# A change to a kernel

A Trainium2 kernel in raw Bass. Each change is traced through the code before it is run; then its result is given, and at the end why.

## The inputs

From the reference program:

~~~python
D_MODEL = 1024
BATCH = 1
SEQ = 512
DEPTH = 1
N_META = 16
BLOCK = 128
WINDOW = 128
PAD_FRONT = BLOCK - N_META
ATTN_HEADS = 8
ATTN_KV_HEADS = 2
HEAD_DIM = 64
ROPE_THETA = 10000.0
ATTN_Q_W = ATTN_HEADS * HEAD_DIM
ATTN_KV_W = ATTN_KV_HEADS * HEAD_DIM
GLA_HEADS = 4
GLA_KEY_DIM = 64
GLA_VAL_DIM = 128
GLA_K_W = GLA_HEADS * GLA_KEY_DIM
GLA_V_W = GLA_HEADS * GLA_VAL_DIM
GLA_GATE_RANK = 16
GLA_GATE_NORM = 16.0
GLA_CHUNK = 64
N_GROUPS = 4
EXPERTS_PER_GROUP = 8
EXPERT_TOP_K = 2
EXPERT_FF = 256
NORM_EPS = 1e-6
MASK_VALUE = -1e30
IN_WIDTHS = (ATTN_Q_W, ATTN_KV_W, ATTN_KV_W,
             GLA_K_W, GLA_K_W, GLA_V_W, GLA_V_W,
             GLA_GATE_RANK,
             D_MODEL, D_MODEL)
IN_TOTAL = sum(IN_WIDTHS)
kernel_name = "hybrid_swa_sink_gla_hmoe_meta"
_drawn_inputs = setup_inputs
def setup_inputs(seed: int = 0) -> dict:
    key = jax.random.key(seed)
    ks = jax.random.split(key, 20)
    f32 = jnp.float32
    def nrm(k, shape, scale):
        return jax.random.normal(k, shape, f32) * scale
    L = DEPTH
    E = EXPERTS_PER_GROUP
    return {
        "x": nrm(ks[0], (BATCH, SEQ, D_MODEL), 1.0),
        "meta_tokens": nrm(ks[1], (N_META, D_MODEL), 1.0),
        "norm1_w": 1.0 + nrm(ks[2], (L, D_MODEL), 0.02),
        "w_in": nrm(ks[3], (L, D_MODEL, IN_TOTAL), D_MODEL ** -0.5),
        "q_norm_w": 1.0 + nrm(ks[4], (L, HEAD_DIM), 0.02),
        "k_norm_w": 1.0 + nrm(ks[5], (L, HEAD_DIM), 0.02),
        "attn_sinks": nrm(ks[6], (L, ATTN_HEADS), 0.5),
        "gla_gate_up": nrm(ks[7], (L, GLA_GATE_RANK, GLA_K_W), GLA_GATE_RANK ** -0.5),
        "gla_gate_bias": nrm(ks[8], (L, GLA_K_W), 0.02),
        "gla_norm_w": 1.0 + nrm(ks[9], (L, GLA_VAL_DIM), 0.02),
        "w_attn_branch": nrm(ks[10], (L, ATTN_Q_W, D_MODEL), ATTN_Q_W ** -0.5),
        "w_gla_branch": nrm(ks[11], (L, GLA_V_W, D_MODEL), GLA_V_W ** -0.5),
        "w_out": nrm(ks[12], (L, D_MODEL, D_MODEL), D_MODEL ** -0.5),
        "norm2_w": 1.0 + nrm(ks[13], (L, D_MODEL), 0.02),
        "router_group": nrm(ks[14], (L, D_MODEL, N_GROUPS), D_MODEL ** -0.5),
        "router_expert": nrm(ks[15], (L, N_GROUPS, D_MODEL, E), D_MODEL ** -0.5),
        "expert_w_gate": nrm(ks[16], (L, N_GROUPS, E, D_MODEL, EXPERT_FF), D_MODEL ** -0.5),
        "expert_w_up": nrm(ks[17], (L, N_GROUPS, E, D_MODEL, EXPERT_FF), D_MODEL ** -0.5),
        "expert_w_down": nrm(ks[18], (L, N_GROUPS, E, EXPERT_FF, D_MODEL), EXPERT_FF ** -0.5),
    }
def setup_inputs(seed=0):
    import zlib
    import numpy as np
    out = dict(_drawn_inputs(seed))
    spreads = {}
    factors = {'q_norm_w': 8.0,
     'k_norm_w': 7.59,
     'attn_sinks': 8.0,
     'gla_gate_bias': 7.129,
     'gla_norm_w': 3.216,
     'norm2_w': 2.89}
    for name, (base, spread) in spreads.items():
        noise = np.random.default_rng([zlib.crc32(name.encode()), seed]).standard_normal(out[name].shape)
        drawn = base * np.exp(spread * noise) if base else spread * noise
        out[name] = __import__('jax').numpy.asarray(drawn.astype(out[name].dtype))
    for name, factor in factors.items():
        out[name] = (out[name] * factor).astype(out[name].dtype)
    return out
~~~

## The kernel

This version passes the check below. Parts that the changes do not touch are left out, as marked.

~~~python
from contextlib import ExitStack
import numpy as np
import concourse.bass as bass
from concourse import mybir
F32 = mybir.dt.float32
F32R = mybir.dt.float32r
BF16 = mybir.dt.bfloat16
U32 = mybir.dt.uint32
I32 = mybir.dt.int32
ALU = mybir.AluOpType
ACT = mybir.ActivationFunctionType
AX = mybir.AxisListType
D = 1024
T = 512
P = 128
NB = T // P
KT = D // P
NM = 16
XC = NM + T
HQ, HKV, DH = 8, 2, 64
GH, GK, GV = 4, 64, 128
GC = 64
NCH = T // GC
RANK = 16
NG, EPG, FF = 4, 8, 256
NE = NG * EPG
EPS = 1e-6
SCALE = DH ** -0.5
NEG = -1e30
CW = 256
SLOT = 64
PAIRS = NE // 2
BODIES = PAIRS // 2
RING = 5
ZERO_AT = 6
ROW_BODIES = (4, 5)
ROW_GROUP = 2
STAGES = 3
ADDED = BODIES - len(ROW_BODIES)
PART = 32
PARTS = (0, 2, 3, 5)
PACK = PART + NM
GU_BANK = (0, 1)
H_BANK = 5
FIRST_H_BANKS = (3, 7)
DOWN_BANKS = ((4, 5), (6, 7))
ROWS_BANKS = (0, 1, 3, 2)
W_BANK = 2
SCATTER_BANKS = (4, 7, 5, 6)
LATE_BANKS = (4, 7, 0, 6)
LAST_BANKS = (0, 1, 2, 3, 4, 5, 6, 7)
PICK_BANKS = (1, 2, 3, 5)
TOTAL_BANK = 0
QA, KA, QG, KG, VG, RG, GD, GA, GG = 0, 512, 768, 1024, 1280, 1792, 2304, 2320, 3344
LOGITS = 2 * NG + NE
WO = 22
KW = P + NM
CST = {}
_o = 0
for _n, _w in (("ident", 128), ("mask", 288), ("cc", NB * DH), ("ss", NB * DH), ("ccm", DH), ("ssm", DH),
               ("slots", SLOT), ("pad", LOGITS), ("att_mask", 128), ("tok", NB + 1), ("copies", 128), ("own_head", HQ)):
    CST[_n] = (_o, _o + _w)
    _o += _w
NCST = _o
def shape_tables():
    c = np.zeros((P, NCST + T), np.float32)
    c[:, NCST:] = np.arange(T, dtype=np.float32) - 2 * T
    def put(name, value):
        a, b = CST[name]
        c[:value.shape[0], a:b] = value.reshape(value.shape[0], -1)
    i, j = np.arange(P)[:, None], np.arange(P)[None, :]
    put("ident", np.eye(P, dtype=np.float32))
    prev = np.where(j > i, 0.0, NEG)
# ... lines 74 to 77 left out
    def angles(pos):
        a = pos.astype(np.float32)[..., None] * inv
        return (np.concatenate([np.cos(a), np.cos(a)], -1), np.concatenate([-np.sin(a), np.sin(a)], -1))
    cc, ss = angles(NM + np.arange(T).reshape(NB, P).T)
# ... lines 82 to 86 left out
    put("slots", np.tile(np.arange(1, SLOT + 1, dtype=np.float32), (P, 1)))
# ... lines 88 to 91 left out
    put("tok", np.concatenate([np.tile(np.arange(NB, dtype=np.float32) * P - 2 * T, (P, 1)), i.astype(np.float32)], 1))
    put("copies", (np.arange(NM)[:, None] == j % NM).astype(np.float32))
    heads = np.arange(HQ)[None, :]
    put("own_head", (i // NM == 2 * (heads % 4) + heads // 4).astype(np.float32))
    return c
class Banks:
    def __init__(self, tiles, full, free, families):
        self.tiles, self.full, self.free, self.families = tiles, full, free, families
        self.uses = [0] * len(tiles)
        self.turn = {f: 0 for f in families}
        self.where = {}
    def take(self, pe, family, name):
        ring = self.families[family]
        b = ring[self.turn[family] % len(ring)]
        self.turn[family] += 1
        if self.uses[b]:
            pe.wait_ge(self.free[b], self.uses[b])
        self.uses[b] += 1
        self.where[name] = (b, self.uses[b])
        return self.tiles[b]
    def done(self, name):
        return self.full[self.where[name][0]]
    def filled(self, name):
        b, n = self.where[name]
        return self.full[b], n
    def get(self, name):
        return self.tiles[self.where[name][0]]
    def read(self, name):
        return self.free[self.where[name][0]]
    def emptied(self, name):
        b, n = self.where[name]
        return self.free[b], n
def weight_chunks():
    out = [("gd", GD, RANK, KT), ("qg", QG, CW, KT), ("kg", KG, CW, KT), ("vg", VG, CW, KT), ("vg", VG + CW, CW, KT),
           ("kva", KA, CW, KT), ("qa", QA, CW, KT), ("qa", QA + CW, CW, KT), ("rg", RG, CW, KT), ("rg", RG + CW, CW, KT)]
    for q in range(4):
        out += [("ga", GA + q * CW, CW, KT), ("gg", GG + q * CW, CW, KT)]
    for half in range(2):
        out += [("wg", half * 512, 512, 4), ("wa", half * 512, 512, 4)]
    out += [("wo", q * CW, CW, KT) for q in range(4)]
    return out
CHUNKS = weight_chunks()
NCHUNK = len(CHUNKS)
EARLY_DMAS = 2
CONST_DMAS = 18
def split_buffer(c):
    return c % 2 if c < WO else (2, 3, 0, 1)[c - WO]
def last_unit(c):
    kind = CHUNKS[c][0]
    if kind in ("gd", "kg", "vg", "kva"):
        return ("unit", c, "m")
    return ("unit", c, 1 if kind in ("qg", "ga", "gg") else 3)
# ... lines 144 to 165 left out
    def product(n):
        b, i = pairs[n]
        return [("PV", b, i)] + ([("onorm", b)] if i == 3 else [])
# ... lines 169 to 205 left out
SCHEDULE = schedule()
HI_ORDER = [step[1] for step in SCHEDULE if step[0] in ("prep", "hi")]
LO_ORDER = [step[1] for step in SCHEDULE if step[0] in ("prep", "lo")]
RG_ORDER = [step[1:] for step in SCHEDULE if step[0] == "unit" and CHUNKS[step[1]][0] == "rg"]
def layer_kernel(nc, x, meta_tokens, norm1_w, w_in, q_norm_w, k_norm_w, attn_sinks, gla_gate_up, gla_gate_bias,
                 gla_norm_w, w_attn_branch, w_gla_branch, w_out, norm2_w, router_rows, norm2_rows,
                 expert_w_gate, expert_w_up, expert_w_down, table, triangle, rows_hbm, out):
    with ExitStack() as ctx:
        def sb(name, shape, dt=F32):
            return ctx.enter_context(nc.sbuf_tensor(name, shape, dt))
        def sem(name):
            return ctx.enter_context(nc.semaphore(name))
        h = sb("h", [P, NB, D])
        cst = sb("cst", [P, NCST])
# ... lines 220 to 233 left out
        def C(name, rows=P):
            a, b = CST[name]
            return cst[0:rows, a:b]
# ... lines 237 to 241 left out
        def at(name, offset, shape, dt=F32):
            size = int(np.prod(shape[1:])) * 4
            assert offset + size <= arena_size, (name, offset, size, arena_size)
            return nc.alloc_sbuf_tensor_at(name, shape, dt, offset=arena_start + offset)
# ... lines 246 to 251 left out
        G = 82 * K1
# ... lines 253 to 278 left out
        Q = G + 64 * K1 + 256
# ... lines 280 to 282 left out
        Y = Q + 8 * K1
# ... lines 284 to 296 left out
        def more(name, shape, dt=F32):
            t = at(name, place[0], shape, dt)
            place[0] += (int(np.prod(shape[1:])) * (2 if dt == BF16 else 4) + 31) // 32 * 32
            return t
# ... lines 301 to 327 left out
        WE = arena_size - 96 * K1
# ... lines 329 to 331 left out
        group = more("group", [P, NB, 4, NG])
# ... lines 333 to 338 left out
        n_round = more("n_round", [P, 12])
        rounds_i = more("rounds_i", [P, 1], I32)
# ... lines 341 to 344 left out
        y_no = more("y_no", [P, PAIRS], U32)
        back_no = more("back_no", [P, 2, NB], U32)
        flags = logits[:, :, 0:NE]
        spare = C("mask")
        y_name = spare[:, 0:PAIRS]
        row_name = spare[:, PAIRS:2 * PAIRS]
        back_name = spare[:, 2 * PAIRS:2 * PAIRS + 3 * NB].rearrange("p (c b) -> p c b", b=NB)
        member = spare[:, 2 * PAIRS + 3 * NB:2 * PAIRS + 4 * NB]
        last_round = spare[:, 2 * PAIRS + 4 * NB:2 * PAIRS + 4 * NB + 1]
# ... lines 354 to 368 left out
        y_hbm = nc.dram_tensor("y_hbm", (2 * T, D), F32, kind="Internal").ap()
# ... lines 370 to 376 left out
        def view(t, rows, groups):
            return t[0:rows, 0:groups * DH].rearrange("p (g d) -> p g d", d=DH)
        tiles = [ctx.enter_context(nc.psum_tensor(f"bank{i}", [P, 512], F32)) for i in range(8)]
# ... lines 380 to 425 left out
        s_pe = sem("tensor_chain")
        s_dve = sem("vector_chain")
        s_act = sem("scalar_chain")
        s_pool = sem("gpsimd_chain")
# ... lines 430 to 439 left out
        s_choice = sem("experts_chosen")
        s_rounds = sem("rounds_known")
        s_rank = sem("ranks_moved")
        s_rowhi = sem("rows_hi")
# ... lines 444 to 447 left out
        def sem2(name):
            return [sem(f"{name}{i}") for i in range(2)]
# ... lines 450 to 475 left out
        def w_source(c):
            kind, c0, n, kt = CHUNKS[c]
            if kind == "wa":
                return w_attn_branch[0, :, c0:c0 + n].rearrange("(k p) n -> p k n", p=P)
            if kind == "wg":
                return w_gla_branch[0, :, c0:c0 + n].rearrange("(k p) n -> p k n", p=P)
            if kind == "wo":
                return w_out[0, :, c0:c0 + n].rearrange("(k p) n -> p k n", p=P)
            return w_in[0, :, c0:c0 + n].rearrange("(p k) n -> p k n", k=KT)
        def w_view(t, c):
            kind, c0, n, kt = CHUNKS[c]
            return t[:, 0:kt * n].rearrange("p (k n) -> p k n", k=kt)
        def split(t, c, own):
            return own if c == 0 else w_view(t[split_buffer(c)], c)
        def raw_view(c):
            if c in (WO, WO + 1):
                return w_view(wo_raw[c - WO], c)
            return w_view(wraw[c % 2], c)
        def hi_count(c):
            return HI_ORDER.index(c) + 1
        def lo_count(c):
            return LO_ORDER.index(c) + 1
        def by_block(t):
            return t.rearrange("p (b t) -> p b t", b=NB)
        def by_chunk(b):
            return h[:, b, :].rearrange("p (c k) -> p k c", k=KT)
        def q_heads(b, g):
            return q_tok[:, b, :].rearrange("p (i g d) -> p g i d", g=2, d=DH)[:, g, :, :]
        def keys(b):
            return (max(b - 1, 0) * KW, KW + P if b else KW)
        def head_before(n, k):
            m = n - k
            return (m // 8, m % 8 // 2, m % 2)
        def chain(eng, s):
            count = [0]
            def link(ins):
                count[0] += 1
                ins.then_inc(s, 1)
                eng.wait_ge(s, count[0])
            return link
        def chunks_of(t):
            return t[:, :, :].rearrange("p j (c t) -> p (j c) t", t=GC)
        q0, k0 = q_norm_w[0, :], k_norm_w[0, :]
        hh = DH // 2
        consts = [(cst[:, 0:P], table[:, 0:P]), (norm1_1[:, :], norm1_w), (cst[:, P:], table[:, P:NCST]),
                  (norm1[:, :], norm1_w[0].rearrange("(p k) -> p k", k=KT)),
                  (norm2[:, :], norm2_w[0].rearrange("(p k) -> p k", k=KT)),
                  (qk_w[:, 0, :], q0.partition_broadcast(P)),
                  (qk_w[:, 1, 0:hh], q0[hh:DH].partition_broadcast(P)),
                  (qk_w[:, 1, hh:DH], q0[0:hh].partition_broadcast(P)),
# ... lines 526 to 532 left out
                  (k_tok[:, 0, :], triangle)]
        assert len(consts) == CONST_DMAS
        def slots(j, s):
            c = 32 * (j % 2) + 16 * s
            return tiles[W_BANK][:, c:c + 10]
        def ring_loads(n, e):
            return 32 * (n * len(range(e % RING, NE, RING)) + e // RING + 1)
        def direct(r, i):
            return r * ADDED + sum(1 for k in range(i) if k not in ROW_BODIES)
        def scatter_bank(i, u):
            if i + 1 == BODIES:
                return tiles[LAST_BANKS[u]]
            return tiles[LATE_BANKS[u % 4] if i + 2 == BODIES else SCATTER_BANKS[u % 4]]
        def hidden_bank(s, i):
            if i == 0:
                return tiles[FIRST_H_BANKS[s]][:, 0:2 * P]
            return tiles[H_BANK][:, s * 2 * P:(s + 1) * 2 * P]
        block = ctx.enter_context(nc.Block())
        @block.tensor
        def _(pe):
            def mm3(ps, lhi, llo, rhi, rlo, kt):
                for k in range(kt):
                    nc.tensor.matmul(ps, lhi(k), rhi(k), start=(k == 0), stop=False)
                    nc.tensor.matmul(ps, lhi(k), rlo(k), start=False, stop=False)
                    last = nc.tensor.matmul(ps, llo(k), rhi(k), start=False, stop=(k == kt - 1))
                return last
            def mm_packed(ps, packed, rhi, rlo):
                for k in range(KT):
                    nc.tensor.matmul(ps, packed[:, k, :], rhi(k), start=(k == 0), stop=False)
                    last = nc.tensor.matmul(ps, packed[:, k, :], rlo(k), start=False, stop=(k == KT - 1))
                return last
            link = chain(pe, s_pe)
            def cols(t, a, b):
                return lambda k: t[:, k, a:b]
            def tokens(t, b):
                return lambda k: t[:, b, k, :]
# ... lines 569 to 785 left out
                        nc.tensor.matmul(ps[:, 0:width], q, k, start=True, stop=True).then_inc(banks.done(("S", b, i, j)), 1)
# ... lines 787 to 889 left out
            def oh(j, s, b):
                return onehot[j % 2][:, b, s * P:(s + 1) * P]
            def slot_matmul(s, j, a, z):
                for b in range(NB):
                    last = nc.tensor.matmul(slots(j, s)[:, a:z], oh(j, s, b), info[:, b, 2 * j + s, a:z],
                                            start=(b == 0), stop=(b == NB - 1))
                return last
            pe.wait_ge(banks.free[DOWN_BANKS[1][0]], banks.uses[DOWN_BANKS[1][0]])
            pe.wait_ge(s_rounds, 1)
            rounds = pe.value_load(rounds_i[0:1, 0:1], min_val=1, max_val=T // SLOT)
            with pe.Fori(0, rounds) as r:
                def slot_values(j):
                    for s in range(2):
                        pe.wait_ge(s_oh[s], r * BODIES + j + 1)
                        slot_matmul(s, j, 0, 10).then_inc(s_tkm[s], 1)
                def row_transposes(j, sides=(0, 1)):
                    for s in sides:
                        pe.wait_ge(s_xg[s], 16 * (r * BODIES + j))
                        for half in range(2):
                            g = 2 * s + half
                            if j == BODIES:
                                pe.wait_ge(s_add[ROWS_BANKS[g]], direct(r, BODIES) * 2)
                            for k in range(4):
                                c = (4 * half + k) * P
                                last = nc.tensor.transpose(tiles[ROWS_BANKS[g]][:, k * P:(k + 1) * P], xg[:, s, c:c + P], ident)
                            last.then_inc(s_xt[g], 1)
                def expert_gate_up(i, s, part):
                    for k in range(4 * part, 4 * part + 4):
                        for j in range(2):
                            last = nc.tensor.matmul(tiles[GU_BANK[s]][j * SLOT:(j + 1) * SLOT, :].rearrange("p (f n) -> p f n", f=2),
                                                    xgT[:, k, s * P + j * SLOT:s * P + (j + 1) * SLOT],
                                                    w_ring[(4 * i + 2 * s + j) % RING][:, :, k * FF:(k + 1) * FF],
                                                    start=(k == 0), stop=(k == KT - 1))
                    return last
                def hidden_transposes(s, i):
                    for f in range(2):
                        last = nc.tensor.transpose(hidden_bank(s, i)[:, f * P:(f + 1) * P], hg[s][:, f:FF:2], ident)
                    last.then_inc(s_hTm[s], 1)
                def expert_down(s, half):
                    for f in range(2):
                        for j in range(2):
                            last = nc.tensor.matmul(tiles[DOWN_BANKS[s][half]][j * SLOT:(j + 1) * SLOT, :],
                                                    hT[s][:, f, j * SLOT:(j + 1) * SLOT],
                                                    wd[s][j][:, f, half * 512:(half + 1) * 512],
                                                    start=(f == 0), stop=(f == 1))
                    return last
                def last_scatter(i, n):
                    def add_rows(u, s):
                        b, half = u // 2, u % 2
                        for part in (y_hi, y_lo):
                            last = nc.tensor.matmul(tiles[LAST_BANKS[u]][:, :], onehotT[i % 2][s][:, b, :],
                                                    part[s][:, half * 512:(half + 1) * 512], start=(s == 0 and part is y_hi),
                                                    stop=(s == 1 and part is y_lo))
                        if s == 1:
                            last.then_inc(s_sc[u % 4], 1)
# ... lines 945 to 968 left out
                def hidden(i, n, sides=(0, 1)):
                    for s in sides:
                        pe.wait_ge(s_hg[s], n + 1)
                        hidden_transposes(s, i)
                def down(i, n):
                    for s in range(2) if i else ():
                        pe.wait_ge(s_hT[s], n + 1)
                    for s in range(2):
                        pe.wait_ge(s_hT[s], n + 1)
                        pe.wait_ge(s_add[s], 2 * direct(r, i) + 1)
                        pe.wait_ge(s_add[s + 2], 2 * direct(r, i) + 1)
                        if i - 1 in ROW_BODIES:
                            pe.wait_ge(s_yhi[s], 2 * n)
                        pe.wait_ge(s_wd[s], 32 * n + 32)
                        expert_down(s, 0)
                        expert_down(s, 1).then_inc(s_down[s], 1)
# ... lines 985 to 1060 left out
        def _(sp):
            def load_w(c):
                if c in (WO, WO + 1):
                    sp.wait_ge(*banks.filled(("oT", NB - 1)))
                    sp.dma_start(raw_view(c), w_source(c)).then_inc(s_wo[c - WO], 16)
                    return
                if c >= 2:
                    sp.wait_ge(s_lo, lo_count(c - 4 if c > WO else c - 2))
                sp.dma_start(raw_view(c), w_source(c)).then_inc(s_w[c % 2], 16)
# ... lines 1070 to 1087 left out
            def rows_of(w, e, **by):
                return w[0].rearrange("g e a n -> (g e) a n")[e, :, :].rearrange(by.pop("as_"), **by)
            def load_gate(e, both=True):
                sp.dma_start(w_ring[e % RING][:, 0, :].rearrange("p (k n) -> p k n", k=KT),
                             rows_of(expert_w_gate, e, as_="(p k) n -> p k n", p=P)).then_inc(s_ring[e % RING], 16)
                if both:
                    load_up(e)
            def load_up(e):
                sp.dma_start(w_ring[e % RING][:, 1, :].rearrange("p (k n) -> p k n", k=KT),
                             rows_of(expert_w_up, e, as_="(p k) n -> p k n", p=P)).then_inc(s_ring[e % RING], 16)
            def load_down(pair, slots=(0, 1)):
                for j in slots:
                    sp.dma_start(wd[pair % 2][j][:, :, :],
                                 rows_of(expert_w_down, 2 * pair + j, as_="(p k) n -> p k n", p=P)).then_inc(s_wd[pair % 2], 16)
            def pair_next(pair):
                return [e for e in (2 * pair + RING, 2 * pair + RING + 1) if e < NE]
            def next_gate_up(pair, n, between=()):
                sp.wait_ge(s_gu[pair % 2], n + pair // 2 + 1)
                for e in pair_next(pair):
                    load_gate(e)
                    for done in between:
                        next_down(done, n)
                    between = ()
            def next_down(pair, n):
                sp.wait_ge(s_down[pair % 2], n + pair // 2 + 1)
                load_down(pair + 2)
# ... lines 1114 to 1132 left out
            def store_rows(b):
                sp.wait_ge(s_xs_loc[b], 1)
                sp.dma_start(rows_hbm[b * P:(b + 1) * P, :], xs[b % 2][:, :]).then_inc(s_xsd[b], 16)
# ... lines 1136 to 1152 left out
            rest_of_round(0)
            sp.wait_ge(s_rounds, 1)
            rounds = sp.value_load(rounds_i[0:1, 0:1], min_val=1, max_val=T // SLOT)
            with sp.If(rounds > 1):
# ... lines 1157 to 1171 left out
        def _(act):
# ... lines 1173 to 1176 left out
            def squares(src, rows, width):
                if norms[0]:
                    act.wait_ge(s_mean2, norms[0])
                norms[0] += 1
                nc.scalar.activation(n_sq[0:rows, 0:width], src, ACT.Square).then_inc(s_square, 1)
            def scaled_rows(b):
                if b >= 2:
                    act.wait_ge(s_xsd[b - 2], 16)
                act.wait_ge(s_r2, b + 1)
                nc.scalar.activation(xs[b % 2][:, :].rearrange("p (k c) -> p c k", k=KT),
                                     h[:, b, :].rearrange("p (c k) -> p c k", k=KT), ACT.Copy,
                                     scale=b1[:, b, 5:6]).then_inc(s_xs_loc[b], 1)
            def exps(b):
                act.wait_ge(s_rdiff, b + 1)
                nc.scalar.activation(group[:, b, 3, :], logits[:, b, 0:NG], ACT.Exp, scale=b1[:, b, 5:6], bias=b1[:, b, 6:7],
                                     accum_out=b1[:, b, 8:9]).then_inc(s_rexp, 1)
                nc.scalar.activation(b1[:, b, 9:10], b1[:, b, 7:8], ACT.Exp, scale=b1[:, b, 5:6]).then_inc(s_rexp, 1)
# ... lines 1194 to 1402 left out
            act.wait_ge(s_rexp, 2 * NB)
            nc.scalar.activation(group[:, NB - 1, 3, 0:1], b1[:, NB - 1, 9:10], ACT.Silu)
            act.wait_ge(s_rounds, 1)
            rounds = act.value_load(rounds_i[0:1, 0:1], min_val=1, max_val=T // SLOT)
            with act.Fori(0, rounds) as r:
                def hidden_out(s, i, n):
                    act.wait_ge(s_hTm[1 if i else s], n + 1)
                    nc.scalar.activation(hT[s][:, :, :].rearrange("p f t -> p (f t)"),
                                         hidden_bank(s, i), ACT.Copy).then_inc(s_hT[s], 1)
                def high_rows(i, n):
                    rows = y_rows[ROW_BODIES.index(i)] if i in ROW_BODIES else y_hi
                    if i - 1 == ROW_BODIES[-1]:
                        act.wait_ge(s_ysc, (r + 1) * (32 * len(ROW_BODIES)))
                    for s in range(2):
                        act.wait_ge(s_down[s], n + 1)
                        for half in range(2):
                            nc.scalar.activation(rows[s][:, half * 512:(half + 1) * 512],
                                                 tiles[DOWN_BANKS[s][half]][:, :], ACT.Copy).then_inc(s_yhi[s], 1)
# ... lines 1421 to 1426 left out
                        nc.scalar.activation(hs[s][:, :], tiles[GU_BANK[s]][:, 0:FF], ACT.Silu).then_inc(s_silu[s], 1)
                    if 2 <= i < BODIES - 1:
                        high_rows(i - 1, n - 1)
                    for s in range(2):
                        hidden_out(s, i, n)
                    if i == 0 or i + 1 == BODIES:
                        high_rows(i, n)
                for g in (1, 3):
                    act.wait_ge(s_xt[g], (r + 1) * BODIES + 1)
                    for k in range(4, KT):
                        last = nc.scalar.activation(xgT[:, k, g // 2 * P:(g // 2 + 1) * P],
                                                    tiles[ROWS_BANKS[g]][:, (k - 4) * P:(k - 3) * P], ACT.Copy, scale=norm2[:, k:k + 1])
                    last.then_inc(s_xgT[g], 1)
        @block.vector
        def _(dve):
            link = chain(dve, s_dve)
            norms = [0]
            def norm_mean(src, rows, groups, width):
                norms[0] += 1
                c0 = 8 * (norms[0] % 2)
                mean = stat[0:rows, c0:c0 + groups]
                dve.wait_ge(s_square, norms[0])
                if norms[0] > 2:
                    dve.wait_ge(s_norm, norms[0] - 2)
                link(nc.vector.tensor_reduce(mean, src, AX.X, ALU.add))
                nc.vector.tensor_scalar(mean, mean, 1.0 / width, EPS,
                                        ALU.mult, ALU.add).then_inc(s_mean2, 1)
            nc.vector.memset(stat[:, :], 1.0).then_inc(s_set, 1)
            nc.vector.memset(ones[:, :].bitcast(F32), 1.0).then_inc(s_ones, 1)
            for t in (gdp, xpm):
                nc.vector.memset(t[:, :, NM:PART].bitcast(F32), 0.0).then_inc(s_ones, 1)
            nc.vector.memset(minus_half[:, :], -0.5).then_inc(s_set, 1)
            def tt(o, a, b, op):
                return link(nc.vector.tensor_tensor(o, a, b, op))
            def bc(t, shape, axis=2):
                return t.unsqueeze(axis).to_broadcast(shape)
            def first_of(n, limit, hits, count, out):
                link(nc.vector.tensor_tensor_scan(count, ones[:, 0:n].bitcast(F32), hits, 0.0, ALU.mult, ALU.add))
                link(nc.vector.scalar_tensor_tensor(out, count, limit, hits, ALU.is_le, ALU.mult))
            def weigh(b):
                dve.wait_ge(s_rexp, 2 * b + 2)
# ... lines 1468 to 1474 left out
                link(nc.vector.tensor_tensor_scan(flags[:, b, :], ones[:, 0:NE].bitcast(F32), chosen[:, b, :].bitcast(F32), 0.0,
                                                  ALU.mult, ALU.add))
                link(nc.vector.tensor_scalar(info[:, b, :, 8:10], flags[:, b, :].rearrange("p (r j) -> p r j", j=2), 1.5, None,
                                             ALU.is_gt))
                parts = info[:, b, :, 2:8].rearrange("p r (j t) -> p r j t", t=3)
# ... lines 1480 to 1484 left out
            def row_number(j, m, s):
                dve.wait_ge(s_seen[s], m + 1)
                for k in range(2):
                    dve.wait_ge(s_tkm[k], m + 1)
                p = 2 * j + s
                nc.vector.tensor_scalar(row_name[:, p:p + 1], slots(j, s)[:, 0:1], slots(j, s)[:, 1:2], None, ALU.add).then_inc(s_block[s], 1)
                dve.wait_ge(s_block[s], m + 1)
                nc.vector.tensor_scalar(row_no[:, p:p + 1], row_name[:, p:p + 1], 2.0 * T, None, ALU.add).then_inc(s_idx[s], 1)
            for step in SCHEDULE:
                kind = step[0]
# ... lines 1495 to 1526 left out
                elif kind == "xm" and step[1] == 0:
# ... lines 1528 to 1530 left out
                    dve.wait_ge(s_rstd, NB + 1)
                    nc.vector.tensor_scalar(xm[:, :], xm[:, :], rstd[0:NM, NB:NB + 1], None, ALU.mult).then_inc(s_xr, 1)
                elif kind == "xm":
                    dve.wait_ge(s_const, (CONST_DMAS - EARLY_DMAS) * 16)
# ... lines 1535 to 1585 left out
                elif kind == "z":
                    dve.wait_ge(s_const, (CONST_DMAS - EARLY_DMAS) * 16)
                    nc.vector.tensor_scalar(nsinks[:, :], sinks[:, :], -1.0, None, ALU.mult).then_inc(s_set, 1)
                    for j in range(2):
                        dve.wait_ge(*banks.filled(("z", j)))
# ... lines 1591 to 1733 left out
                elif kind == "route":
# ... lines 1735 to 1745 left out
                    link(nc.vector.max(out=group_max[:, b, :], in_=logits[:, b, 0:2 * NG]))
                    link(nc.vector.tensor_scalar(group[:, b, 0, :], gl, group_max[:, b, 0:1], None, ALU.is_equal))
                    first_of(NG, 1.0, group[:, b, 0, :], group[:, b, 1, :], group[:, b, 2, :])
                    link(nc.vector.tensor_scalar(group[:, b, 0, :], group[:, b, 2, :], 2.0e38, -1.0e38, ALU.mult, ALU.add))
                    tt(in_group[:, b, :].rearrange("p (g e) -> p g e", g=NG), el, bc(group[:, b, 0, :], [P, NG, EPG]), ALU.min)
                    link(nc.vector.max(out=best[:, b, :], in_=in_group[:, b, :]))
                    link(nc.vector.tensor_scalar(e_tmp[:, b, :], in_group[:, b, :], best[:, b, 1:2], None, ALU.is_equal))
                    link(nc.vector.tensor_scalar(b1[:, b, 6:7], best[:, b, 0:1], best[:, b, 1:2], 1.0, ALU.is_equal, ALU.add))
                    first_of(NE, b1[:, b, 6:7], e_tmp[:, b, :], rank[:, b, :], second[:, b, :])
                    nc.vector.scalar_tensor_tensor(chosen[:, b, :], in_group[:, b, :], best[:, b, 1:2], second[:, b, :],
# ... lines 1756 to 1762 left out
                elif kind == "pick":
# ... lines 1764 to 1774 left out
                    nc.vector.tensor_tensor(onehot_r[:, b, :].rearrange("p (e t) -> p e t", e=4),
                                            C("slots").unsqueeze(1).to_broadcast(full), bc(rank[:, b, 0:4], full),
                                            ALU.is_equal).then_inc(s_ohr, 1)
                elif kind == "rowlo":
                    b = step[1]
                    dve.wait_ge(s_rowhi, b + 1)
                    nc.vector.scalar_tensor_tensor(mlo[:, b, :, :], by_chunk(b), b1[:, b, 5:6], mhi[:, b, :, :].bitcast(F32),
                                                   ALU.mult, ALU.subtract).then_inc(s_rowlo, 1)
            def build_onehot(j, s):
                full = [P, NB, 2, SLOT]
                nc.vector.tensor_tensor(onehot[j % 2][:, :, s * P:(s + 1) * P].rearrange("p b (e t) -> p b e t", e=2),
                                        C("slots").unsqueeze(1).unsqueeze(1).to_broadcast(full),
                                        rank[:, :, 4 * j + 2 * s:4 * j + 2 * s + 2].unsqueeze(3).to_broadcast(full),
                                        ALU.is_equal).then_inc(s_oh[s], 1)
            dve.wait_ge(s_ranked, NB + 1)
            link(nc.vector.tensor_reduce(n_round[:, 0:1], tiles[TOTAL_BANK][:, 0:NE], AX.X, ALU.max))
            link(nc.vector.tensor_scalar(n_round[:, 4:4 + T // SLOT], C("slots")[:, 0:T // SLOT], float(SLOT), n_round[:, 0:1],
                                         ALU.mult, ALU.is_lt))
            link(nc.vector.tensor_reduce(n_round[:, 1:2], n_round[:, 4:4 + T // SLOT], AX.X, ALU.add))
            nc.vector.tensor_scalar(rounds_i[:, :], n_round[:, 1:2], 1.0, None, ALU.add).then_inc(s_rounds, 1)
            for s in range(2):
                for g in range(2):
                    dve.wait_ge(s_pick[g], 1)
                    picked = tiles[PICK_BANKS[g]][:, :].rearrange("p (k t) -> p k t", k=2)[:, :, s * P:(s + 1) * P]
                    last = nc.vector.tensor_tensor(xgT[:, 2 * g:2 * g + 2, s * P:(s + 1) * P], picked,
                                                   bc(norm2[:, 2 * g:2 * g + 2], [P, 2, P]), ALU.mult)
                last.then_inc(s_xgT[2 * s], 1)
            weigh(NB - 2)
            weigh(NB - 1)
            tok = C("tok")
            link(nc.vector.scalar_tensor_tensor(back_name[:, 2, :], group[:, :, 2, ROW_GROUP], -4.0 * T, tok[:, 0:NB],
                                                ALU.mult, ALU.add))
            for c in range(2):
                link(nc.vector.tensor_scalar(back_name[:, c, :], back_name[:, 2, :], tok[:, NB:NB + 1], (14.0 + c) * T,
                                             ALU.add, ALU.add))
            dve.wait_ge(s_rounds, 1)
            rounds = dve.value_load(rounds_i[0:1, 0:1], min_val=1, max_val=T // SLOT)
            with dve.Fori(0, rounds) as r:
                def slot_weights(j):
                    if j <= 1:
                        dve.wait_ge(s_pwm, r + 1)
                    for s in range(2):
                        if j:
                            row_number(j, r * BODIES + j, s)
                        else:
                            link(nc.vector.tensor_scalar(row_name[:, s:s + 1], slots(0, s)[:, 0:1], slots(0, s)[:, 1:2], None, ALU.add))
                        dve.wait_ge(s_idx[s], r * BODIES + j + 1)
                        if j in ROW_BODIES:
                            p = 2 * j + s
                            for half in range(2):
                                rows = slice(half * SLOT, (half + 1) * SLOT)
                                placed = nc.vector.scalar_tensor_tensor(y_name[rows, p:p + 1], slots(j, s)[rows, 8 + half:9 + half],
                                                                        float(T), row_name[rows, p:p + 1], ALU.mult, ALU.add)
                                link(placed)
                            link(nc.vector.tensor_scalar(y_no[:, p:p + 1], y_name[:, p:p + 1], 2.0 * T, None, ALU.add))
                        for half in range(2):
                            rows = slice(half * SLOT, (half + 1) * SLOT)
                            last = nc.vector.tensor_reduce(pair_w[rows, 2 * j + s:2 * j + s + 1],
                                                           slots(j, s)[rows, 2 + 3 * half:5 + 3 * half], AX.X, ALU.add)
                    last.then_inc(s_pw, 1)
                def rows_weighted(j, parts=range(4)):
                    for g in parts:
                        s, half = g // 2, g % 2
                        dve.wait_ge(s_xt[g], r * BODIES + j + 1)
                        nc.vector.tensor_tensor(xgT[:, 4 * half:4 * half + 4, s * P:(s + 1) * P],
                                                tiles[ROWS_BANKS[g]][:, :].rearrange("p (k t) -> p k t", k=4),
                                                bc(norm2[:, 4 * half:4 * half + 4], [P, 4, P]), ALU.mult).then_inc(s_xgT[g], 1)
                def next_onehots(j):
                    for s in range(2):
                        if j == 2:
                            dve.wait_ge(s_pwm, r + 1)
                        else:
                            dve.wait_ge(s_tkm[s], r * BODIES + max(j - 1, 1))
                    for s in range(2):
                        build_onehot(j, s)
                def onehot_rows(j):
                    for s in range(2):
                        p = 2 * j + s
                        nc.vector.tensor_scalar(onehotT[j % 2][s][:, :, :].rearrange("p b t -> p (b t)"), row_names,
                                                row_name[:, p:p + 1], None, ALU.is_equal).then_inc(s_ohT[s], 1)
                def rows_back_known():
                    link(nc.vector.tensor_scalar(last_round[:, :], n_round[:, 1:2], 0.0, None, ALU.is_equal))
                    link(nc.vector.tensor_scalar(n_round[:, 1:2], n_round[:, 1:2], -1.0, None, ALU.add))
                    link(nc.vector.tensor_scalar(member[:, :], group[:, :, 2, ROW_GROUP], last_round[:, 0:1], None, ALU.mult))
                    link(nc.vector.tensor_scalar(last_round[:, :], last_round[:, :], -8.0 * T, None, ALU.mult))
                    link(nc.vector.tensor_scalar(back_no[:, :, :], back_name[:, 0:2, :], last_round[:, 0:1], None, ALU.add))
                def add_back(part):
                    for q in range(4 * part, 4 * part + 4):
                        k, b = q % STAGES, q // 2
                        dve.wait_ge(s_back[k], 16 * (r * len(range(k, 2 * NB, STAGES)) + q // STAGES + 1))
                        dve.wait_ge(s_backadd, r * (2 * NB) + q + 1)
                        nc.vector.scalar_tensor_tensor(h[:, b, :], back[k][:, :], member[:, b:b + 1], h[:, b, :],
                                                       ALU.mult, ALU.add).then_inc(s_backadd, 1)
                def low_rows(n, sides=(0, 1)):
                    for s in sides:
                        for half in range(2):
                            cols_ = slice(half * 512, (half + 1) * 512)
                            dve.wait_ge(s_yhi[s], 2 * n + half + 1)
                            last = nc.vector.tensor_tensor(y_lo[s][:, cols_], tiles[DOWN_BANKS[s][half]][:, :],
                                                           y_hi[s][:, cols_].bitcast(F32), ALU.subtract)
                        last.then_inc(s_ylo[s], 1)
                def rows_added(i):
                    for k in range(4):
                        dve.wait_ge(s_add[k], 2 * direct(r, i) + 1)
                def add_rows(i):
                    for u in range(8):
                        b, half = u // 2, u % 2
                        cols_ = slice(half * 512, (half + 1) * 512)
                        dve.wait_ge(s_sc[u % 4], 2 * direct(r, i) + u // 4 + 1)
                        if u == 0:
                            rows_added(i)
                        if u == 0 and i + 2 >= BODIES:
                            dve.wait_ge(s_backadd, r * (2 * NB) + 4 * (i + 3 - BODIES) + 1)
                        nc.vector.tensor_tensor(h[:, b, cols_], h[:, b, cols_], scatter_bank(i, u)[:, :],
                                                ALU.add).then_inc(s_add[u % 4], 1)
# ... lines 1890 to 1894 left out
                for i in range(BODIES):
                    n = r * BODIES + i
                    dve.wait_ge(s_pw, n + 1)
                    for s in range(2):
                        if s == 1 and i + 1 == BODIES:
                            dve.wait_ge(s_ysc, (r + 1) * (32 * len(ROW_BODIES)))
                            low_rows(n - 1)
                            rows_added(i - 1)
# ... lines 1903 to 1906 left out
                    if i == 0:
# ... lines 1908 to 1910 left out
                        low_rows(n, (0,))
                    elif 2 <= i < BODIES - 1 and i - 1 not in ROW_BODIES:
                        low_rows(n - 1)
                    if i + 1 < BODIES:
                        rows_weighted(i + 1, (2, 3, 0, 1) if i == 1 else range(4))
                    if i == 0:
                        low_rows(n, (1,))
                    if i >= 1 and i - 1 not in ROW_BODIES:
                        add_rows(i - 1)
                    if i + 1 == BODIES:
                        rows_added(i)
                        add_back(1)
                    elif i == ROW_BODIES[0]:
                        rows_back_known()
                    if i >= 1 and i + 2 < BODIES:
# ... lines 1926 to 1928 left out
                            row_number(0, n + 1, k)
                    if i >= 1 and i + 3 < BODIES:
                        next_onehots(i + 3)
                    elif i + 3 == BODIES:
                        for s in range(2):
                            dve.wait_ge(s_tkm[s], r * BODIES + BODIES - 1)
                        nc.vector.tensor_scalar(rank[:, :, :], rank[:, :, :], -float(SLOT), None, ALU.add).then_inc(s_rank, 1)
                        dve.wait_ge(s_rank, r + 3)
                        for s in range(2):
                            build_onehot(0, s)
                    if i + 1 < BODIES and i + 1 not in ROW_BODIES:
                        onehot_rows(i + 1)
                low_rows(r * BODIES + BODIES - 1)
                add_rows(BODIES - 1)
                rows_weighted(BODIES, (0, 2))
        @block.gpsimd
        def _(pool):
            link = chain(pool, s_pool)
            norms = [0]
            def tt(o, a, b, op=ALU.mult):
                return nc.gpsimd.tensor_tensor(o, a, b, op)
            def rms(rows, groups):
                norms[0] += 1
                c0 = 8 * (norms[0] % 2)
                pool.wait_ge(s_mean2, norms[0])
                tt(rstd[0:rows, 0:groups], stat[0:rows, c0:c0 + groups], minus_half[0:rows, 0:groups], ALU.pow)\
                    .then_inc(s_norm, 1)
                pool.wait_ge(s_norm, norms[0])
            def rope(x_, cosw, sinw, xn, t, dst, rows, groups, done, count):
                hh = DH // 2
                rms(rows, groups)
                link(tt(xn, x_, rstd[0:rows, 0:groups].unsqueeze(2).to_broadcast([rows, groups, DH])))
                tt(t[:, :, 0:hh], xn[:, :, hh:DH], sinw[:, :, 0:hh])
                link(tt(t[:, :, hh:DH], xn[:, :, 0:hh], sinw[:, :, hh:DH]))
                link(tt(xn, xn, cosw))
                tt(dst, xn, t, ALU.add).then_inc(done, 1)
                pool.wait_ge(done, count)
            nc.gpsimd.memset(gdT[:, :], 1.0).then_inc(s_set2, 1)
            nc.gpsimd.memset(kvm[:, P:2 * P], 0.0).then_inc(s_set2, 1)
# ... lines 1968 to 2048 left out
            def gather(j, s, m):
                pool.wait_ge(s_idx[s], m + 1)
                tt(pause[:, 1 + s:2 + s], pause[:, 0:1], pause[:, 0:1], ALU.add).then_inc(s_seen[s], 1)
                nc.gpsimd.indirect_dma_start(out=xg[:, s, :], out_offset=None, in_=rows_hbm,
                                             in_offset=bass.IndirectOffsetOnAxis(ap=row_no[:, 2 * j + s:2 * j + s + 1], axis=0),
                                             bounds_check=T - 1, oob_is_err=False).then_inc(s_xg[s], 16)
            pool.wait_ge(s_tri, 3)
            for b in range(NB):
                pool.wait_ge(s_xsd[b], 16)
            pool.wait_ge(s_rounds, 1)
            rounds = pool.value_load(rounds_i[0:1, 0:1], min_val=1, max_val=T // SLOT)
            with pool.Fori(0, rounds) as r:
                def scatter_rows(i):
                    for s in range(2):
                        pool.wait_ge(s_pw, r * BODIES + i + 1)
                        pool.wait_ge(s_yhi[s], r * (2 * BODIES) + 2 * i + 2)
                        c = 11 + 2 * ROW_BODIES.index(i) + s
                        tt(pause[:, c:c + 1], pause[:, 0:1], pause[:, 0:1], ALU.add)
                        nc.gpsimd.indirect_dma_start(out=y_hbm, out_offset=bass.IndirectOffsetOnAxis(ap=y_no[:, 2 * i + s:2 * i + s + 1], axis=0),
                                                     in_=y_rows[ROW_BODIES.index(i)][s][:, :], in_offset=None,
                                                     bounds_check=2 * T - 1, oob_is_err=False).then_inc(s_ysc, 16)
                def rows_back():
                    pool.wait_ge(s_ysc, (r + 1) * (32 * len(ROW_BODIES)))
                    pool.wait_ge(s_pw, r * BODIES + ROW_BODIES[0] + 3)
                    for q in range(2 * NB):
                        k = q % STAGES
                        pool.wait_ge(s_backadd, r * (2 * NB) + max(q - STAGES + 2, 1))
                        tt(pause[:, 15 + q:16 + q], pause[:, 0:1], pause[:, 0:1], ALU.add)
                        nc.gpsimd.indirect_dma_start(out=back[k][:, :], out_offset=None, in_=y_hbm,
                                                     in_offset=bass.IndirectOffsetOnAxis(ap=back_no[:, q % 2, q // 2:q // 2 + 1], axis=0),
                                                     bounds_check=2 * T - 1, oob_is_err=False).then_inc(s_back[k], 16)
# ... lines 2080 to 2093 left out
_INS = ["x", "meta_tokens", "norm1_w", "w_in", "q_norm_w", "k_norm_w", "attn_sinks", "gla_gate_up", "gla_gate_bias",
        "gla_norm_w", "w_attn_branch", "w_gla_branch", "w_out", "norm2_w", "router_rows", "norm2_rows",
        "expert_w_gate", "expert_w_up", "expert_w_down"]
def lay_out(inputs):
    inputs = {k: np.asarray(v) for k, v in inputs.items()}
    rows = np.zeros((P, KT, LOGITS), np.float32)
    rows[:, :, 0:NG] = inputs["router_group"][0].reshape(KT, P, NG).transpose(1, 0, 2)
    rows[:, :, 2 * NG:] = inputs["router_expert"][0].reshape(NG, KT, P, EPG).transpose(2, 1, 0, 3).reshape(P, KT, NE)
    inputs["router_rows"] = rows
    inputs["norm2_rows"] = inputs["norm2_w"][0].reshape(KT, P).T
    return inputs
def kernel(**inputs):
# ... lines 2106 to 2110 left out
    for name in _INS:
        a = np.ascontiguousarray(inputs[name])
        arrays[f"in_{name}"] = a
        args.append(nc.dram_tensor(f"in_{name}", a.shape, mybir.dt.from_np(a.dtype), kind="ExternalInput").ap())
    table = shape_tables()
    arrays["table"] = table
    args.append(nc.dram_tensor("table", table.shape, F32, kind="ExternalInput").ap())
    arrays["triangle"] = np.triu(np.ones((P, P), np.float32), 1)
    args.append(nc.dram_tensor("triangle", (P, P), F32, kind="ExternalInput").ap())
    args.append(nc.dram_tensor("rows_hbm", (T, D), F32, kind="Internal").ap())
    args.append(nc.dram_tensor("out", (1, T, D), F32, kind="ExternalOutput").ap())
# ... lines 2122 to 2125 left out
~~~

## The check

Each version is built for the chip and then run in the instruction-level simulator with its race detector on. The run must end, and the outputs must be finite and agree with the reference within bounds. A version can fail by a data race, a semaphore race, a deadlock, NaN or inf, wrong values, a read of memory that it has not written, or a refusal by the build. The simulator fills memory that was never written with NaN and refuses most reads of bytes that still belong to an earlier tile. The race detector takes semaphore waits and drains, with what follows from them, as order. Queue order serves between TensorE's matmuls and transposes, except in the row-tile case below; on another engine it does not order a compute instruction's write after an earlier compute instruction's read, whatever the distance. It also counts as data races, when nothing orders them, two engines on one PSUM bank and 32-partition quadrant, reads included; two matmuls from different row tiles of one tiling mode into one bank and quadrant; and two Pool instructions in which different Q7 cores both read or both write the same 16 partitions, the cores being counted from each operand's start partition. A wait on an engine's compute instruction covers its earlier compute instructions. Most reads of SBUF or PSUM bytes last written under another tensor's name are refused, padding included.

## Change 1, to the kernel above

~~~diff
--- before.py
+++ after.py
@@ -37,6 +37,7 @@
 ROW_GROUP = 2
 STAGES = 3
 ADDED = BODIES - len(ROW_BODIES)
+LINKS = 2 + 6 * len(ROW_BODIES) + 5
 PART = 32
 PARTS = (0, 2, 3, 5)
 PACK = PART + NM
@@ -506,8 +507,8 @@
         def head_before(n, k):
             m = n - k
             return (m // 8, m % 8 // 2, m % 2)
-        def chain(eng, s):
-            count = [0]
+        def chain(eng, s, count=None):
+            count = [0] if count is None else count
             def link(ins):
                 count[0] += 1
                 ins.then_inc(s, 1)
@@ -1439,7 +1440,8 @@
                     last.then_inc(s_xgT[g], 1)
         @block.vector
         def _(dve):
-            link = chain(dve, s_dve)
+            linked = [0]
+            link = chain(dve, s_dve, linked)
             norms = [0]
             def norm_mean(src, rows, groups, width):
                 norms[0] += 1
@@ -1791,7 +1793,7 @@
             link(nc.vector.tensor_scalar(n_round[:, 4:4 + T // SLOT], C("slots")[:, 0:T // SLOT], float(SLOT), n_round[:, 0:1],
                                          ALU.mult, ALU.is_lt))
             link(nc.vector.tensor_reduce(n_round[:, 1:2], n_round[:, 4:4 + T // SLOT], AX.X, ALU.add))
-            nc.vector.tensor_scalar(rounds_i[:, :], n_round[:, 1:2], 1.0, None, ALU.add).then_inc(s_rounds, 1)
+            nc.vector.tensor_scalar(rounds_i[:, :], n_round[:, 1:2], 2.0, None, ALU.add).then_inc(s_rounds, 1)
             for s in range(2):
                 for g in range(2):
                     dve.wait_ge(s_pick[g], 1)
@@ -1809,7 +1811,12 @@
                                              ALU.add, ALU.add))
             dve.wait_ge(s_rounds, 1)
             rounds = dve.value_load(rounds_i[0:1, 0:1], min_val=1, max_val=T // SLOT)
+            ahead_of_rounds, in_round = linked[0], [0]
             with dve.Fori(0, rounds) as r:
+                def link_in_round(ins):
+                    in_round[0] += 1
+                    ins.then_inc(s_dve, 1)
+                    dve.wait_ge(s_dve, r * LINKS + ahead_of_rounds + in_round[0])
                 def slot_weights(j):
                     if j <= 1:
                         dve.wait_ge(s_pwm, r + 1)
@@ -1817,7 +1824,7 @@
                         if j:
                             row_number(j, r * BODIES + j, s)
                         else:
-                            link(nc.vector.tensor_scalar(row_name[:, s:s + 1], slots(0, s)[:, 0:1], slots(0, s)[:, 1:2], None, ALU.add))
+                            link_in_round(nc.vector.tensor_scalar(row_name[:, s:s + 1], slots(0, s)[:, 0:1], slots(0, s)[:, 1:2], None, ALU.add))
                         dve.wait_ge(s_idx[s], r * BODIES + j + 1)
                         if j in ROW_BODIES:
                             p = 2 * j + s
@@ -1825,8 +1832,8 @@
                                 rows = slice(half * SLOT, (half + 1) * SLOT)
                                 placed = nc.vector.scalar_tensor_tensor(y_name[rows, p:p + 1], slots(j, s)[rows, 8 + half:9 + half],
                                                                         float(T), row_name[rows, p:p + 1], ALU.mult, ALU.add)
-                                link(placed)
-                            link(nc.vector.tensor_scalar(y_no[:, p:p + 1], y_name[:, p:p + 1], 2.0 * T, None, ALU.add))
+                                link_in_round(placed)
+                            link_in_round(nc.vector.tensor_scalar(y_no[:, p:p + 1], y_name[:, p:p + 1], 2.0 * T, None, ALU.add))
                         for half in range(2):
                             rows = slice(half * SLOT, (half + 1) * SLOT)
                             last = nc.vector.tensor_reduce(pair_w[rows, 2 * j + s:2 * j + s + 1],
@@ -1853,11 +1860,11 @@
                         nc.vector.tensor_scalar(onehotT[j % 2][s][:, :, :].rearrange("p b t -> p (b t)"), row_names,
                                                 row_name[:, p:p + 1], None, ALU.is_equal).then_inc(s_ohT[s], 1)
                 def rows_back_known():
-                    link(nc.vector.tensor_scalar(last_round[:, :], n_round[:, 1:2], 0.0, None, ALU.is_equal))
-                    link(nc.vector.tensor_scalar(n_round[:, 1:2], n_round[:, 1:2], -1.0, None, ALU.add))
-                    link(nc.vector.tensor_scalar(member[:, :], group[:, :, 2, ROW_GROUP], last_round[:, 0:1], None, ALU.mult))
-                    link(nc.vector.tensor_scalar(last_round[:, :], last_round[:, :], -8.0 * T, None, ALU.mult))
-                    link(nc.vector.tensor_scalar(back_no[:, :, :], back_name[:, 0:2, :], last_round[:, 0:1], None, ALU.add))
+                    link_in_round(nc.vector.tensor_scalar(last_round[:, :], n_round[:, 1:2], 0.0, None, ALU.is_equal))
+                    link_in_round(nc.vector.tensor_scalar(n_round[:, 1:2], n_round[:, 1:2], -1.0, None, ALU.add))
+                    link_in_round(nc.vector.tensor_scalar(member[:, :], group[:, :, 2, ROW_GROUP], last_round[:, 0:1], None, ALU.mult))
+                    link_in_round(nc.vector.tensor_scalar(last_round[:, :], last_round[:, :], -8.0 * T, None, ALU.mult))
+                    link_in_round(nc.vector.tensor_scalar(back_no[:, :, :], back_name[:, 0:2, :], last_round[:, 0:1], None, ALU.add))
                 def add_back(part):
                     for q in range(4 * part, 4 * part + 4):
                         k, b = q % STAGES, q // 2
@@ -1941,6 +1948,7 @@
                 low_rows(r * BODIES + BODIES - 1)
                 add_rows(BODIES - 1)
                 rows_weighted(BODIES, (0, 2))
+                assert in_round[0] == LINKS
         @block.gpsimd
         def _(pool):
             link = chain(pool, s_pool)
~~~

### Trace

1. Hunks in order.
   - `LINKS = 2 + 6 * len(ROW_BODIES) + 5`: a Python constant, 19 with two row bodies.
   - `chain(eng, s, count=None)`: the counter list can be supplied by the caller.
   - Vector block: `linked = [0]` is passed to `chain` on `s_dve`.
   - `rounds_i` becomes `n_round[:, 1:2] + 2.0` instead of `+ 1.0`, signalled on `s_rounds`.
   - `ahead_of_rounds, in_round` and `link_in_round`, whose wait is `r * LINKS + ahead_of_rounds + in_round[0]`.
   - `slot_weights`, `rows_back_known`: `link` becomes `link_in_round`, touching `row_name`, `y_name`, `y_no`, `last_round`, `n_round`, `member`, `back_no`.
   - A build-time `assert in_round[0] == LINKS`.

2. Trip count. `n_round[:, 4:12]` marks each k in 1..8 with `64*k < max`, and its sum is c. Before, rounds = c+1, which is ceil(max/64). Now it is c+2. With 512 tokens, two experts each and 32 experts, the mean load is 32. For max at most 64, c = 0 and rounds goes from 1 to 2. `max_val=T // SLOT` is 8, so 2 or 3 is inside the declared range. All five engines load the same `rounds_i`, so their trip counts agree.

3. Does the new assert hold? `slot_weights(0)` calls `link_in_round` once per s, giving 2. For j = 4 and j = 5, each s has two `placed` plus one `y_no`, so 3 × 2 × 2 = 12. `rows_back_known` has 5 and is called only at `i == ROW_BODIES[0]`. The total is 19, if `slot_weights` runs once per j per round, which `s_pw` at `n + 1` requires. The Python body is traced once, so `in_round` ends at 19 and the build goes through.

4. Are the waits right on a second trip? Let A = `ahead_of_rounds`, read after the last `link` before the loop. Trip 0 waits for A+1 to A+19. Trip 1, first link: the count stands at A+19, the instruction raises it to A+20, and the wait is 19+A+1 = A+20. The last link waits for A+38. With the old `link`, trip 1 would wait for A+1, already met, so nothing would order `last_round` before its reader; the new form closes that. Only the Vector engine increments `s_dve` in the printed text. A plain `link` on an unprinted line of the loop would break the count; none is printed.

5. What does the surplus round compute? At i = 5, `rank` drops by 64, so with c = 0 every rank is at most 0 and no comparison with `C("slots")` (1..64) is true. `slot_matmul` therefore gives 0 in all ten columns. `row_name` = 0 and `row_no` = 1024, beyond `bounds_check=T - 1` with `oob_is_err=False`. `xg` keeps round 0's finite rows. `pair_w` reduces zeros to 0, so hidden rows weighted by it give zero products. Token names start from `arange(T) - 2*T`, never 0, so `onehotT` built against `row_name` 0 selects nothing either. `h` receives zeros.

6. Scattered rows: `y_name` = 0·T + 0 and `y_no` = 1024, past `2 * T - 1` = 1023, so `y_hbm` is not overwritten.

7. Does the fetch back still happen once, although the last trip is no longer the one with the counter at 0? In trip 0, `n_round[:, 1:2]` is 0, so `last_round` = 1, then the counter becomes -1. `member` is the group flag, and `back_no` loses 8T and lands at c·T + token for members. Trip 0 thus adds the rows, after `s_ysc` has reached 64. In trip 1, -1 is not equal to 0: `last_round` is 0, `member` is 0, and `back_no` stays at 8T or more, out of bounds. `back[k]` still holds round 0's finite bytes and is multiplied by 0. The rows are added exactly once.

8. Could `back` be NaN in rows never fetched? In trip 0, non-members are out of bounds with member 0, as in the version that passes with this counter equal to 0. Trip 1 reads the same tiles, so no new unwritten byte is reached.

9. `s_backadd`. Trip 0 adds 8 increments on top of an initial 1 (the `+ 1` in `add_back` needs it), reaching 9. Trip 1, q = 0: the Pool waits for 8 + 1 = 9, so every earlier add has read `back`. q = 3 waits for 10, meaning add 0 of this trip is done before `back[0]` is refilled. `s_back[k]` advances by 3, 3, 2 per trip, matching `len(range(k, 8, 3))`.

10. Rewritten buffers. `member` in trip 1 follows its readers in `add_back`: `add_rows(7)` of trip 0 waited `s_backadd` 9. `back_no` was read by fetches whose `s_back` the Vector engine waited on. `y_no` was read by scatters covered by `s_ysc` 64 at i = 7. `y_rows` is rewritten by ScalarE after its own wait for 64 at i = 6.

11. `row_name[:, s:s+1]` is rewritten at `slot_weights(0)` before the printed `s_idx` wait. Is the earlier read by `row_no` ordered? That read raised `s_idx`; the Pool's gather waited on it, the transposes of `BODIES` waited `s_xg`, and `rows_weighted(BODIES, ...)` waited `s_xt`. That path precedes trip 1.

12. PSUM on trip 1. `down(0)` waits `s_add` ≥ 2·6+1 = 13, which is the initial 1 plus 12, so all `LAST_BANKS` reads are over. `s_xt` ends trip 0 at 9; `rows_weighted(1)` in trip 1 waits for 10. `hidden(0)` into banks 3 and 7 waits `s_hg`, a Vector instruction later than those reads. `s_rank` goes 3, then 4.

13. `pause` cells 11..22 are written again on trip 1. In between, a gather's `s_seen`, waited by the Vector engine before `s_idx`, which the Pool waits on, orders the two writes.

14. Left out: the body of `with sp.If(rounds > 1)`, `rest_of_round`, `first_outputs`, `first_slot_weights`, `scatter`. The weight reloads of trip 1 and the final stores depend on them. The printed helpers carry a round term (`s_gu` at `n + pair // 2 + 1`, `ring_loads(n, e)`), as does `s_wd` at `32 * n + 32`.

15. Weighing. The arithmetic leaves the result unchanged, and every printed semaphore continues across the round boundary. The riskiest access is the chain on `last_round`, `member` and `back_no` in the second trip, closed by `dve.wait_ge(s_dve, r * LINKS + ahead_of_rounds + in_round[0])`. The forecast is a pass; the residual risk is a data race in the unprinted second-round code, which one round never exercised.

Verdict before the run: it passes the check (chance of passing: 68 in 100).

### Result

The version passed the check.

## Why change 1 passed

A near version failed with a data race:

~~~text
RaceCondition: Single-core race (core 0)
READ(cst) without proper synchronization with prior op WRITE(cst) which is DVE instruction #836, but this READ is only synchronized with DVE instructions through #835.
Prior Instruction I-6821 : DVE TensorScalarPtr wait:S[row_numbers_ready0]>=R[DVE_tmp_6812] out=[dt.float32@cst_set+136:[[1429, 64], [1, 1]]] in=[dt.float32@bank2_set+8:[[512, 64], [1, 1]], 512, dt.float32@cst_set+152:[[1429, 64], [1, 1]]] op0=AluOpType.mult reverse0=False op1=AluOpType.add reverse1=False apply_transpose=False is_tensor_scalar_addr=False is_scalar_tensor_tensor=True is_tensor_tensor_scan=False negate_second_output=False  update:S[vector_chain]++1
[cut]
~~~

From that version to this one:

~~~diff
--- before.py
+++ after.py
@@ -38,4 +38,5 @@
 STAGES = 3
 ADDED = BODIES - len(ROW_BODIES)
+LINKS = 2 + 6 * len(ROW_BODIES) + 5
 PART = 32
 PARTS = (0, 2, 3, 5)
@@ -507,6 +508,6 @@
             m = n - k
             return (m // 8, m % 8 // 2, m % 2)
-        def chain(eng, s):
-            count = [0]
+        def chain(eng, s, count=None):
+            count = [0] if count is None else count
             def link(ins):
                 count[0] += 1
@@ -1440,5 +1441,6 @@
         @block.vector
         def _(dve):
-            link = chain(dve, s_dve)
+            linked = [0]
+            link = chain(dve, s_dve, linked)
             norms = [0]
             def norm_mean(src, rows, groups, width):
@@ -1810,5 +1812,10 @@
             dve.wait_ge(s_rounds, 1)
             rounds = dve.value_load(rounds_i[0:1, 0:1], min_val=1, max_val=T // SLOT)
+            ahead_of_rounds, in_round = linked[0], [0]
             with dve.Fori(0, rounds) as r:
+                def link_in_round(ins):
+                    in_round[0] += 1
+                    ins.then_inc(s_dve, 1)
+                    dve.wait_ge(s_dve, r * LINKS + ahead_of_rounds + in_round[0])
                 def slot_weights(j):
                     if j <= 1:
@@ -1818,5 +1825,5 @@
                             row_number(j, r * BODIES + j, s)
                         else:
-                            link(nc.vector.tensor_scalar(row_name[:, s:s + 1], slots(0, s)[:, 0:1], slots(0, s)[:, 1:2], None, ALU.add))
+                            link_in_round(nc.vector.tensor_scalar(row_name[:, s:s + 1], slots(0, s)[:, 0:1], slots(0, s)[:, 1:2], None, ALU.add))
                         dve.wait_ge(s_idx[s], r * BODIES + j + 1)
                         if j in ROW_BODIES:
@@ -1826,6 +1833,6 @@
                                 placed = nc.vector.scalar_tensor_tensor(y_name[rows, p:p + 1], slots(j, s)[rows, 8 + half:9 + half],
                                                                         float(T), row_name[rows, p:p + 1], ALU.mult, ALU.add)
-                                link(placed)
-                            link(nc.vector.tensor_scalar(y_no[:, p:p + 1], y_name[:, p:p + 1], 2.0 * T, None, ALU.add))
+                                link_in_round(placed)
+                            link_in_round(nc.vector.tensor_scalar(y_no[:, p:p + 1], y_name[:, p:p + 1], 2.0 * T, None, ALU.add))
                         for half in range(2):
                             rows = slice(half * SLOT, (half + 1) * SLOT)
@@ -1854,9 +1861,9 @@
                                                 row_name[:, p:p + 1], None, ALU.is_equal).then_inc(s_ohT[s], 1)
                 def rows_back_known():
-                    link(nc.vector.tensor_scalar(last_round[:, :], n_round[:, 1:2], 0.0, None, ALU.is_equal))
-                    link(nc.vector.tensor_scalar(n_round[:, 1:2], n_round[:, 1:2], -1.0, None, ALU.add))
-                    link(nc.vector.tensor_scalar(member[:, :], group[:, :, 2, ROW_GROUP], last_round[:, 0:1], None, ALU.mult))
-                    link(nc.vector.tensor_scalar(last_round[:, :], last_round[:, :], -8.0 * T, None, ALU.mult))
-                    link(nc.vector.tensor_scalar(back_no[:, :, :], back_name[:, 0:2, :], last_round[:, 0:1], None, ALU.add))
+                    link_in_round(nc.vector.tensor_scalar(last_round[:, :], n_round[:, 1:2], 0.0, None, ALU.is_equal))
+                    link_in_round(nc.vector.tensor_scalar(n_round[:, 1:2], n_round[:, 1:2], -1.0, None, ALU.add))
+                    link_in_round(nc.vector.tensor_scalar(member[:, :], group[:, :, 2, ROW_GROUP], last_round[:, 0:1], None, ALU.mult))
+                    link_in_round(nc.vector.tensor_scalar(last_round[:, :], last_round[:, :], -8.0 * T, None, ALU.mult))
+                    link_in_round(nc.vector.tensor_scalar(back_no[:, :, :], back_name[:, 0:2, :], last_round[:, 0:1], None, ALU.add))
                 def add_back(part):
                     for q in range(4 * part, 4 * part + 4):
@@ -1942,4 +1949,5 @@
                 add_rows(BODIES - 1)
                 rows_weighted(BODIES, (0, 2))
+                assert in_round[0] == LINKS
         @block.gpsimd
         def _(pool):
~~~

The extra round makes the Vector loop body run at least twice, and the place most likely to break is the link chain on `s_dve` in the second trip. The old `link` bakes its threshold into the body when it is traced, as `eng.wait_ge(s, count[0])`. In trip 1 that count is already met, so the wait orders nothing. The new wait, `dve.wait_ge(s_dve, r * LINKS + ahead_of_rounds + in_round[0])`, moves by 19 per trip, which equals the links printed in the body (2 + 12 + 5), and the assert checks the count at build.

The near version kept `link` in the loop. Its message names as prior a write to `cst` that reads `bank2_set`, waits on `row_numbers_ready0`, multiplies and adds, and updates `vector_chain`. That is `placed` writing `y_name`, which lies in `spare = C("mask")`. The reader is cut from the message; it is likely the next instruction that reads `y_name`, `nc.vector.tensor_scalar(y_no[:, p:p + 1], ...)`, synchronized only through #835 while the write is #836. The rule, from the message and the check, is that a read needs a wait or an explicit drain covering the write; the Vector engine page likewise says its per-op DRAIN does not make a same-engine read-after-write safe. In a single trip the constants were right, which protected the old lines.

On a chip. No chip run of this version is shown, and a pass in the simulator leaves that open.

The trace in hindsight. The forecast was right. Step 4 decided it: the old `link` in trip 1 waits on a count already met, and 19+A+1 = A+20 is the repaired wait. It illustrated this with `last_round`; the near run reported `y_name` first, the same fault.

The race that step 15 still feared in unprinted second-round code did not appear in this run. The other numbers recount: 19 links, `s_add` 13, `s_backadd` 9, `s_xt` 9 then 10, row 1024 beyond both bounds.

Steps 5, 9 and 12 rest partly on left-out lines (the use of `pair_w`, the initial `s_backadd` and `s_add` increments), and step 14 on the unseen `sp.If` body. The pass settles these doubts in the simulator for these inputs; a third round is not run.

To carry over. When a change makes a runtime loop take a further trip, check that each wait inside the body on a semaphore that every trip raises further carries a per-trip term equal to the increments per trip; on such a semaphore a threshold fixed at trace time is already met on the second trip.
